# A change to a kernel

A Trainium2 kernel in Tile for eight cores. Each change is traced through the code before it is run; then its result is given, and at the end why.

## The inputs

From the reference program:

~~~python
D_MODEL = 1024
BATCH = 1
SEQ = 256
DEPTH = 2
HEAD_DIM = D_MODEL // 8
DILATED_CONFIGS = ((128, 1), (512, 4), (2048, 16))
N_GROUPS = len(DILATED_CONFIGS)
N_SLOT_HEADS = 4
N_ATTN_HEADS = N_GROUPS * N_SLOT_HEADS
QKV_WIDTH = 3 * N_ATTN_HEADS * HEAD_DIM
ATTN_WIDTH = N_SLOT_HEADS * HEAD_DIM
N_MEM = 256
N_MEM_HEADS = 4
MEM_WIDTH = N_MEM_HEADS * HEAD_DIM
N_FOURIER_GROUPS = 4
FOURIER_GROUP_DIM = HEAD_DIM
FOURIER_WIDTH = N_FOURIER_GROUPS * FOURIER_GROUP_DIM
MIX_WIDTH = ATTN_WIDTH + MEM_WIDTH
D_FF = ((8 * D_MODEL // 3 + 255) // 256) * 256
N_EXPERTS = 8
TOP_K = 2
D_FF_EXPERT = 7 * D_MODEL // 2
ALPHA = (2.0 * DEPTH) ** 0.25
BETA = (8.0 * DEPTH) ** -0.25
LN_EPS = 1e-5
NEG_INF = -1e30
N_EVEN = (DEPTH + 1) // 2
N_ODD = DEPTH // 2
kernel_name = "hybrid_dilated_fourier_memory_moe_encoder"
~~~

The reference program's inputs, by name, type and shape, before any split over the cores:

~~~text
x: bfloat16 [1, 256, 1024]
mem: bfloat16 [1, 256, 1024]
a_w_in: bfloat16 [1, 1024, 5120]
a_w_mem_kv: bfloat16 [1, 1024, 1024]
a_w_out: bfloat16 [1, 1024, 1024]
a_ln1_g: bfloat16 [1, 1024]
a_ln1_b: bfloat16 [1, 1024]
a_ffn_gate: bfloat16 [1, 1024, 2816]
a_ffn_up: bfloat16 [1, 1024, 2816]
a_ffn_down: bfloat16 [1, 2816, 1024]
a_ln2_g: bfloat16 [1, 1024]
a_ln2_b: bfloat16 [1, 1024]
b_w_in: bfloat16 [1, 1024, 1024]
b_fourier_g: bfloat16 [1, 4, 128]
b_w_mem_kv: bfloat16 [1, 1024, 1024]
b_w_out: bfloat16 [1, 1024, 1024]
b_ln1_g: bfloat16 [1, 1024]
b_ln1_b: bfloat16 [1, 1024]
b_router_w: bfloat16 [1, 1024, 8]
b_router_b: bfloat16 [1, 8]
b_moe_gate: bfloat16 [1, 8, 1024, 3584]
b_moe_up: bfloat16 [1, 8, 1024, 3584]
b_moe_down: bfloat16 [1, 8, 3584, 1024]
b_ln2_g: bfloat16 [1, 1024]
b_ln2_b: bfloat16 [1, 1024]
~~~

## The kernel

This version passes the check below. Parts that the changes do not touch are left out, as marked.

~~~python
import numpy as np
import concourse.bass as bass
from concourse import mybir
F32 = mybir.dt.float32
BF = mybir.dt.bfloat16
I32 = mybir.dt.int32
ALU = mybir.AluOpType
AF = mybir.ActivationFunctionType
AX = mybir.AxisListType
GROUPS = [list(range(8))]
ALL = ("core_a", "core_b", "hbm")
ALPHA = float(4.0 ** 0.25)
EPS = 1e-5
BIG = 1e34
def input_shard_spec():
    return {
        "a_ffn_gate": (None, None, ALL),
        "a_ffn_up": (None, None, ALL),
        "a_ffn_down": (None, ALL, None),
        "b_moe_gate": (None, ALL, None, None),
        "b_moe_up": (None, ALL, None, None),
        "b_moe_down": (None, ALL, None, None),
    }
def _bf16(a):
    import ml_dtypes
    return np.ascontiguousarray(a).astype(ml_dtypes.bfloat16)
def _constants():
    p = np.arange(128)
    ident = np.eye(128, dtype=np.float32)
# ... lines 30 to 71 left out
def kernel(tc, ins, outs):
# ... lines 73 to 76 left out
    cst_core_f = nc.inline_tensor(core_f_np, name="cst_core_f")
    V, A, P, S, G = nc.vector, nc.scalar, nc.tensor, nc.sync, nc.gpsimd
    pid = nc.partition_id()
    ismem = nc.snap((pid + 2) // 8, min_val=0, max_val=1)
    par = nc.snap(pid % 2, min_val=0, max_val=1)
    grp = nc.snap(pid % 4, min_val=0, max_val=3)
    half = nc.snap(pid // 4, min_val=0, max_val=1)
    from contextlib import ExitStack
    with ExitStack() as es:
        es.enter_context(tc.manual_schedule(engines={mybir.EngineType.SP, mybir.EngineType.Activation}))
        keep = es.enter_context(tc.sbuf_pool(name="keep", bufs=1))
        psp = es.enter_context(tc.psum_pool(name="psp", bufs=4))
        def pbig():
            return psp.tile([128, 512], F32, tag="big", name="pbig")
        def ph():
            return psp.tile([128, 512], F32, tag="h", name="ph")
        def phb():
            return psp.tile([128, 1024], BF, tag="h", name="phb")
        cmn = keep.tile([128, 1154], BF, name="cmn")
        cb = keep.tile([128, 1024], BF, name="cb")
        cf = keep.tile([128, 152], F32, name="cf")
# ... lines 98 to 102 left out
        BLK, XO = 24576, 6 * 24576 + 16384
        arena = es.enter_context(tc.sbuf_pool(name="arena", bufs=1))
        cur = {}
        def at(region, shape, dt, name):
            n = int(np.prod(shape[1:])) * (2 if dt == BF else 4)
            o = cur.get(region, region)
            cur[region] = o + (n + 31) // 32 * 32
            return arena.tile(shape, dt, name=name, offset=o)
        wg = [arena.tile([128, 8, 512], BF, name=f"wg{j}", offset=j * BLK) for j in range(4)]
        wu = [arena.tile([128, 8, 512], BF, name=f"wu{j}", offset=j * BLK + 8192) for j in range(4)]
        wd = [arena.tile([128, 4, 1024], BF, name=f"wd{j}", offset=j * BLK + 16384) for j in range(4)]
        R4, R5, R6, RX = 4 * BLK, 5 * BLK, 6 * BLK, XO + 8192
        gb = keep.tile([128, 72], F32, name="gb")
        ones = keep.tile([128, 128], F32, name="ones")
        V.memset(ones[:], 1.0 / 1024.0)
        zeros = keep.tile([128, 128], BF, name="zeros")
        V.memset(zeros[:], 0.0)
        epsc = keep.tile([128, 1], F32, name="epsc")
        V.memset(epsc[:], EPS)
        xres = keep.tile([128, 8, 32], F32, name="xres")
        k2T = keep.tile([128, 256], BF, name="k2T")
        v2 = keep.tile([128, 2, 128], BF, name="v2")
        w2in = at(XO, [128, 8, 256], BF, "w2in")
        w2out = at(XO, [128, 2, 1024], BF, "w2out")
        rw = keep.tile([128, 8, 8], BF, name="rw")
        rwf = keep.tile([128, 8, 8], F32, name="rwf")
        src = keep.tile([128, 8, 8, 32], BF, name="src")
        recv = keep.tile([128, 8, 256], BF, name="recv")
        every = keep.tile([128, 8, 256], BF, name="every")
        lgx = keep.tile([8, 8, 32], F32, name="lgx")
        lgs = keep.tile([8, 32], F32, name="lgs")
        pay = keep.tile([128, 256], BF, name="pay")
        zt = keep.tile([128, 8, 32], F32, name="zt")
        sq = keep.tile([128, 8, 32], F32, name="sq")
        st = keep.tile([128, 64], F32, name="st")
        ms = keep.tile([128, 64], F32, name="ms")
        tm = keep.tile([128, 64], F32, name="tm")
        queue = []
        def pump(n, after):
            for _ in range(min(n, len(queue))):
                for d in queue.pop(0)():
                    if after is not None:
                        tc.add_manual_dep(d.ins, after.ins.name, mybir.DependencyInfo(
                            mybir.DependencyClass.Sync, mybir.DependencyReason.DATA), reason="pace")
        def rsqrt(o, i):
            A.activation(out=o, in_=i, func=AF.Ln, bias=epsc[:, 0:1], scale=1.0)
            A.activation(out=o, in_=o, func=AF.Exp, scale=-0.5)
        def table(silu):
            A.preload_act_table_set("silu_and_others" if silu else "natural_log_exp_and_others")
        def a2a():
            with tc.collective(replica_groups=GROUPS, shared_outs=[recv[:]], sems=1) as cc:
                (sem,) = cc.sems
                inc = cc.remote_dma_broadcast_einops(
                    recv[:], src[:].rearrange("p s b t -> p s (b t)"), remote_sem=sem,
                    rearrange="R p S f -> S p R f")
                cc.wait_inc(sem, inc, acquire=[recv[:]])
        def ag(dst, s, pat="R p f -> S p R f"):
            with tc.collective(replica_groups=GROUPS, shared_outs=[dst], sems=1) as cc:
                (sem,) = cc.sems
                inc = cc.remote_dma_broadcast_einops(dst, s, remote_sem=sem, repeat=pat)
                cc.wait_inc(sem, inc, acquire=[dst])
        def agx(extra=False):
            dst = every[:].rearrange("p b (r t) -> p b r t", r=8)
            with tc.collective(replica_groups=GROUPS, shared_outs=[every[:], lgx[:]] if extra else [every[:]],
                               sems=2 if extra else 1) as cc:
                if extra:
                    inc2 = cc.remote_dma_broadcast_einops(lgx[:], lgs[:], remote_sem=cc.sems[1],
                                                          repeat="R p f -> S p R f")
                inc = cc.remote_dma_broadcast_einops(dst, pay[:, 0:256].rearrange("p (b t) -> p b t", b=8),
                                                     remote_sem=cc.sems[0], repeat="R p b t -> S p b R t")
                if extra:
                    cc.wait_inc(cc.sems[1], inc2, acquire=[lgx[:]])
                cc.wait_inc(cc.sems[0], inc, acquire=[every[:]])
        def layernorm(gi, bi, want_bf=True):
            ps = pbig()
            for r in range(8):
                P.matmul(ps[:, 0:256], lhsT=ident, rhs=recv[:, r, :], start=r == 0, stop=r == 7)
            zf = zt[:].rearrange("p b t -> p (b t)")
            V.scalar_tensor_tensor(out=zf, in0=xres[:].rearrange("p b t -> p (b t)"), scalar=ALPHA,
                                   in1=ps[:, 0:256], op0=ALU.mult, op1=ALU.add)
            A.activation(out=sq[:].rearrange("p b t -> p (b t)"), in_=zf, func=AF.Square)
            V.tensor_reduce(out=st[:, 0:32], in_=zt[:].rearrange("p b t -> p t b"), axis=AX.X, op=ALU.add)
            V.tensor_reduce(out=st[:, 32:64], in_=sq[:].rearrange("p b t -> p t b"), axis=AX.X, op=ALU.add)
            p2 = pbig()
            P.matmul(p2[:, 0:64], lhsT=ones[:], rhs=st[:], start=True, stop=True)
            V.tensor_copy(ms[:], p2[:, 0:64])
            V.tensor_tensor(out=tm[:, 0:32], in0=ms[:, 0:32], in1=ms[:, 0:32], op=ALU.mult)
            V.tensor_tensor(out=tm[:, 32:64], in0=ms[:, 32:64], in1=tm[:, 0:32], op=ALU.subtract)
            rsqrt(tm[:, 0:32], tm[:, 32:64])
            bc = lambda ap: ap.unsqueeze(1).to_broadcast([128, 8, 32])
            bg = lambda ap: ap.unsqueeze(2).to_broadcast([128, 8, 32])
            V.tensor_tensor(out=sq[:], in0=zt[:], in1=bc(ms[:, 0:32]), op=ALU.subtract)
            V.tensor_tensor(out=zt[:], in0=sq[:], in1=bc(tm[:, 0:32]), op=ALU.mult)
            V.tensor_tensor(out=sq[:], in0=zt[:], in1=bg(gb[:, gi * 8:gi * 8 + 8]), op=ALU.mult)
            last = None
            if want_bf:
                last = V.tensor_tensor(out=pay[:, 0:256].rearrange("p (b t) -> p b t", b=8), in0=sq[:],
                                in1=bg(gb[:, bi * 8:bi * 8 + 8]), op=ALU.add)
            V.tensor_tensor(out=xres[:], in0=sq[:], in1=bg(gb[:, bi * 8:bi * 8 + 8]), op=ALU.add)
            return last
        def final():
            fin = arena.tile([32, 1024], BF, name="fin", offset=2 * BLK)
            for j in range(2):
                pt = ph()
                for i in range(4):
                    b = 4 * j + i
                    P.transpose(pt[0:32, i * 128:(i + 1) * 128], xres[:, b, :], identf)
                if j == 0:
                    V.tensor_copy(fin[:, 0:512], pt[0:32, :])
                else:
                    A.activation(out=fin[:, 512:1024], in_=pt[0:32, :], func=AF.Copy)
            allf = arena.tile([32, 8, 1024], BF, name="allf", offset=BLK)
            ag(allf[:], fin[:])
            S.dma_start(out=outs[0][0].rearrange("(r p) d -> p r d", p=32), in_=allf[:])
        def evac_y(j, ps):
            o = src[:, :, 2 * j:2 * j + 2, :].rearrange("p s b t -> p b s t")
            i = ps[:].rearrange("p (b s t) -> p b s t", b=2, s=8)
            if j % 2 == 0:
                return V.tensor_copy(o, i)
            return A.activation(out=o, in_=i, func=AF.Copy)
        if True:
            xr = at(R4, [128, 2, 1024], BF, "xr")
            mr = at(R4, [128, 2, 1024], BF, "mr")
            wq = at(R4, [128, 8, 256], BF, "wq")
            wk = at(R4, [128, 8, 256], BF, "wk")
            wv = at(R4, [128, 8, 256], BF, "wv")
            wo = at(R5, [128, 2, 1024], BF, "wo")
            w2kv = at(R5, [128, 8, 256], BF, "w2kv")
            gr = at(R6, [72, 128], BF, "gr")
            V.memset(gr[:], 0.0)
            fg = at(R6, [128, 8, 352], BF, "fg")
            fu = at(R6, [128, 8, 352], BF, "fu")
            fd = at(RX, [128, 3, 1024], BF, "fd")
            table(False)
            win = ins["a_w_in"][0].rearrange("(c p) f -> p c f", p=128)
            wmk = ins["a_w_mem_kv"][0].rearrange("(c p) f -> p c f", p=128)
            S.dma_start(out=xr[:], in_=ins["x"][0].rearrange("(t p) d -> p t d", p=128))
            S.dma_start(out=cmn[:], in_=cst_common[:, :])
            S.dma_start(out=wq[:], in_=win[:, :, bass.ds(pid * 256 + ismem * 3072, 256)])
            S.dma_start(out=mr[:], in_=ins["mem"][0].rearrange("(t p) d -> p t d", p=128))
            S.dma_start(out=wk[:], in_=win[:, :, bass.ds(pid * 256 + 1536, 256)], cond=pid < 6,
                        bounds_check="skip_entire_dma")
            S.dma_start(out=wk[:], in_=wmk[:, :, bass.ds(par * 256, 256)], cond=pid >= 6,
                        bounds_check="skip_entire_dma")
            S.dma_start(out=cf[:], in_=cst_core_f[bass.ds(pid, 1), :, :].rearrange("o p f -> (o p) f"))
            S.dma_start(out=cb[:], in_=cst_core_b[bass.ds(pid, 1), :, :].rearrange("o p f -> (o p) f"))
            S.dma_start(out=wv[:], in_=win[:, :, bass.ds(pid * 256 + 3072, 256)], cond=pid < 6,
                        bounds_check="skip_entire_dma")
            S.dma_start(out=wv[:], in_=wmk[:, :, bass.ds(par * 256 + 512, 256)], cond=pid >= 6,
                        bounds_check="skip_entire_dma")
            S.dma_start(out=wo[:], in_=ins["a_w_out"][0, bass.ds(par * 256 + ismem * 512, 256), :].rearrange(
                "(c p) d -> p c d", p=128))
            mg = ins["b_moe_gate"][0, 0].rearrange("(c p) f -> p c f", p=128)
            mu = ins["b_moe_up"][0, 0].rearrange("(c p) f -> p c f", p=128)
            md = ins["b_moe_down"][0, 0].rearrange("(c p) d -> p c d", p=128)
            wkv = ins["b_w_mem_kv"][0].rearrange("(c p) f -> p c f", p=128)
            w2i = ins["b_w_in"][0].rearrange("(c p) f -> p c f", p=128)
            def dma(out, in_):
                return lambda: [S.dma_start(out=out, in_=in_)]
            def vectors():
                r = []
                for i, k in enumerate(("a_ln1_g", "a_ln1_b", "a_ln2_g", "a_ln2_b", "b_ln1_g", "b_ln1_b", "b_ln2_g",
                                       "b_ln2_b")):
                    r.append(S.dma_start(out=gr[i * 8:(i + 1) * 8, :], in_=ins[k][0].rearrange("(b p) -> b p", p=128)))
                r.append(S.dma_start(out=gr[64:65, 0:8], in_=ins["b_router_b"][:, :]))
                r.append(S.dma_start(out=gr[65:66, :], in_=ins["b_fourier_g"][0, bass.ds(grp, 1), :]))
                return r
            def pair(t, w, lo):
                return lambda: [S.dma_start(out=t[:, :, i * 128:(i + 1) * 128],
                                            in_=w[:, :, bass.ds(grp * 128 + i * 512, 128)]) for i in lo]
            def w2o():
                return [S.dma_start(out=w2out[:, i, :], in_=ins["b_w_out"][0, bass.ds(grp * 128 + i * 512, 128), :])
                        for i in range(2)]
            queue += [vectors,
                     dma(fg[:], ins["a_ffn_gate"][0].rearrange("(c p) f -> p c f", p=128)),
                     dma(fu[:], ins["a_ffn_up"][0].rearrange("(c p) f -> p c f", p=128)),
                     pair(w2kv, wkv, (0,)), pair(w2kv, wkv, (1,)),
                     dma(fd[:, 0:2, :], ins["a_ffn_down"][0, 0:256, :].rearrange("(c p) d -> p c d", p=128)),
                     dma(fd[0:96, 2, :], ins["a_ffn_down"][0, 256:352, :]),
                     pair(w2in, w2i, (0,)), pair(w2in, w2i, (1,)), w2o,
                     dma(rw[:], ins["b_router_w"][0].rearrange("(c p) e -> p c e", p=128))]
            def block(j):
                if j == 4:
                    for i in (4, 5, 6):
                        wg.append(arena.tile([128, 8, 512], BF, name=f"wg{i}", offset=i * BLK))
                        wu.append(arena.tile([128, 8, 512], BF, name=f"wu{i}", offset=i * BLK + 8192))
                        if i < 6:
                            wd.append(arena.tile([128, 4, 1024], BF, name=f"wd{i}", offset=i * BLK + 16384))
                q = [lambda: dma(wg[j][:], mg[:, :, j * 512:(j + 1) * 512])(),
                     lambda: dma(wu[j][:], mu[:, :, j * 512:(j + 1) * 512])()]
                if j < 6:
                    q.append(lambda: dma(wd[j][:], md[:, j * 4:(j + 1) * 4, :])())
                return q
            for j in range(4):
                queue += block(j)
            xmT = at(R5, [128, 2, 8, 256], BF, "xmT")
            for i, r in ((0, xr), (1, mr)):
                for t in range(2):
                    pt = phb()
                    for c in range(8):
                        P.transpose(pt[:, c * 128:(c + 1) * 128], r[:, t, c * 128:(c + 1) * 128], ident)
                    o = xmT[:, i, :, t * 128:(t + 1) * 128]
                    iv = pt[:].rearrange("p (c f) -> p c f", c=8)
                    if t == 0:
                        V.tensor_copy(o, iv)
                    else:
                        A.activation(out=o, in_=iv, func=AF.Copy)
            V.tensor_copy(xres[:], xmT[:, 0, :, bass.ds(pid * 32, 32)])
            qT = at(R5, [128, 2, 256], BF, "qT")
            kT = at(R5, [128, 2, 256], BF, "kT")
            vv = at(R5, [128, 2, 256], BF, "vv")
            pq = pbig()
            for h in range(2):
                for c in range(8):
                    P.matmul(pq[:, h * 256:(h + 1) * 256], lhsT=wq[:, c, h * 128:(h + 1) * 128],
                             rhs=xmT[:, 0, c, :], start=c == 0, stop=c == 7)
            A.activation(out=qT[:].rearrange("p h f -> p (h f)"), in_=pq[:], func=AF.Copy, scale=float(128 ** -0.5))
            pk = pbig()
            for h in range(2):
                for c in range(8):
                    P.matmul(pk[:, h * 256:(h + 1) * 256], lhsT=wk[:, c, h * 128:(h + 1) * 128],
                             rhs=xmT[:, bass.ds(ismem, 1), c, :].rearrange("p o f -> p (o f)"), start=c == 0, stop=c == 7)
            V.tensor_copy(kT[:].rearrange("p h f -> p (h f)"), pk[:])
            pv = pbig()
            for t in range(2):
                for c in range(8):
                    P.matmul(pv[:, t * 256:(t + 1) * 256],
                             lhsT=xmT[:, bass.ds(ismem, 1), c, t * 128:(t + 1) * 128].rearrange("p o f -> p (o f)"),
                             rhs=wv[:, c, :], start=c == 0, stop=c == 7)
            A.activation(out=vv[:].rearrange("p t f -> p (t f)"), in_=pv[:], func=AF.Copy)
            sc = at(R4, [128, 2, 2, 256], F32, "sc")
            pr = at(R5, [128, 2, 2, 256], BF, "pr")
            ml = at(R6, [128, 8], F32, "ml")
            nm = at(R6, [128, 4], F32, "nm")
            for t in range(2):
                s_ = pbig()
                for h in range(2):
                    P.matmul(s_[:, h * 256:(h + 1) * 256], lhsT=qT[:, h, t * 128:(t + 1) * 128], rhs=kT[:, h, :],
                             start=True, stop=True)
                for h in range(2):
                    V.scalar_tensor_tensor(out=sc[:, t, h, :], in0=cb[:, t * 256:(t + 1) * 256], scalar=cf[:, h:h + 1],
                                           in1=s_[:, h * 256:(h + 1) * 256], op0=ALU.mult, op1=ALU.add)
                V.tensor_reduce(out=ml[:, t * 2:t * 2 + 2], in_=sc[:, t, :, :], axis=AX.X, op=ALU.max)
                V.tensor_scalar(out=nm[:, t * 2:t * 2 + 2], in0=ml[:, t * 2:t * 2 + 2], scalar1=-1.0, scalar2=None,
                                op0=ALU.mult)
                for h in range(2):
                    k = t * 2 + h
                    last = A.activation(out=pr[:, t, h, :], in_=sc[:, t, h, :], func=AF.Exp, bias=nm[:, k:k + 1], scale=1.0,
                                 accum_out=ml[:, 4 + k:5 + k])
            mlx = at(R6, [128, 8, 8], F32, "mlx")
            pump(3, last)
            ag(mlx[:], ml[:])
            mm = at(R6, [128, 8, 4], F32, "mm")
            V.tensor_tensor(out=mm[:], in0=mlx[:, :, 0:4], in1=cf[:, 2:10].unsqueeze(2).to_broadcast([128, 8, 4]),
                            op=ALU.add)
            mx = at(R6, [128, 4], F32, "mx")
            V.tensor_reduce(out=mx[:], in_=mm[:].rearrange("p r k -> p k r"), axis=AX.X, op=ALU.max)
            ee = at(R6, [128, 9, 4], F32, "ee")
            V.tensor_tensor(out=ee[:, 0:8, :], in0=mm[:], in1=mx[:].unsqueeze(1).to_broadcast([128, 8, 4]),
                            op=ALU.subtract)
            V.tensor_tensor(out=ee[:, 8, :], in0=ml[:, 0:4], in1=mx[:], op=ALU.subtract)
            A.activation(out=ee[:].rearrange("p r k -> p (r k)"), in_=ee[:].rearrange("p r k -> p (r k)"), func=AF.Exp)
            V.tensor_tensor(out=mm[:], in0=ee[:, 0:8, :], in1=mlx[:, :, 4:8], op=ALU.mult)
            V.tensor_reduce(out=mx[:], in_=mm[:].rearrange("p r k -> p k r"), axis=AX.X, op=ALU.add)
            V.reciprocal(mx[:], mx[:])
            hw = at(R6, [128, 4], F32, "hw")
            V.tensor_tensor(out=hw[:], in0=ee[:, 8, :], in1=mx[:], op=ALU.mult)
            prT = at(R5, [128, 2, 2, 2, 128], BF, "prT")
            pt = phb()
            for t in range(2):
# ... lines 373 to 380 left out
                else:
                    A.activation(out=o, in_=iv, func=AF.Copy)
            po = ph()
            for t in range(2):
# ... lines 385 to 390 left out
            for k in range(4):
                if k % 2 == 0:
                    V.tensor_scalar(out=ob[:, k, :], in0=po[:, k * 128:(k + 1) * 128], scalar1=hw[:, k:k + 1],
                                    scalar2=None, op0=ALU.mult)
                else:
                    A.activation(out=ob[:, k, :], in_=po[:, k * 128:(k + 1) * 128], func=AF.Copy, scale=hw[:, k:k + 1])
            pt = phb()
            for t in range(2):
# ... lines 399 to 403 left out
            for j in range(4):
                py = pbig()
                for i in range(2):
                    for h in range(2):
                        b = 2 * j + i
                        P.matmul(py[:, i * 256:(i + 1) * 256], lhsT=wo[:, h, b * 128:(b + 1) * 128], rhs=oT[:, h, :],
                                 start=h == 0, stop=h == 1)
                last = evac_y(j, py)
            pump(4, last)
            a2a()
            pt = phb()
            P.transpose(pt[:, 0:72], gr[:], ident[0:72, 0:72])
            V.tensor_copy(gb[:], pt[:, 0:72])
            last = layernorm(0, 1)
            table(True)
            pump(7, last)
            agx()
            hs = at(RX, [128, 3, 256], F32, "hs")
            ha = at(RX, [128, 3, 256], BF, "ha")
            for f in range(3):
                m = 128 if f < 2 else 96
                pg = ph()
                for w, o in ((fg, 0), (fu, 256)):
                    for c in range(8):
                        P.matmul(pg[0:m, o:o + 256], lhsT=w[:, c, f * 128:f * 128 + m],
                                 rhs=every[:, c, :], start=c == 0, stop=c == 7)
                A.activation(out=hs[0:m, f, :], in_=pg[0:m, 0:256], func=AF.Silu)
                V.tensor_tensor(out=ha[0:m, f, :], in0=hs[0:m, f, :], in1=pg[0:m, 256:512], op=ALU.mult)
            for j in range(4):
                py = pbig()
                for i in range(2):
                    for f in range(3):
                        m = 128 if f < 2 else 96
                        b = 2 * j + i
                        P.matmul(py[:, i * 256:(i + 1) * 256], lhsT=fd[0:m, f, b * 128:(b + 1) * 128],
                                 rhs=ha[0:m, f, :], start=f == 0, stop=f == 2)
                last = evac_y(j, py)
            table(False)
            pump(2, last)
            a2a()
            pk = pbig()
            for c in range(8):
                P.matmul(pk[:, 0:256], lhsT=w2kv[:, c, 0:128], rhs=xmT[:, 1, c, :], start=c == 0, stop=c == 7)
            A.activation(out=k2T[:], in_=pk[:, 0:256], func=AF.Copy)
            pv = pbig()
            for t in range(2):
                for c in range(8):
                    P.matmul(pv[:, t * 128:(t + 1) * 128], lhsT=xmT[:, 1, c, t * 128:(t + 1) * 128],
                             rhs=w2kv[:, c, 128:256], start=c == 0, stop=c == 7)
            A.activation(out=v2[:].rearrange("p t f -> p (t f)"), in_=pv[:, 0:256], func=AF.Copy)
            V.tensor_copy(rwf[:], rw[:])
            last = layernorm(2, 3)
            pump(4, last)
            agx()
        cur[RX] = RX
        cur.pop(XO)
        if True:
            for j in (4, 5, 6):
                queue += block(j)
            pu = ph()
            for t in range(2):
                for c in range(8):
                    P.matmul(pu[:, t * 128:(t + 1) * 128], lhsT=every[:, c, t * 128:(t + 1) * 128],
                             rhs=w2in[:, c, 0:128], start=c == 0, stop=c == 7)
            pq = ph()
            for c in range(8):
                P.matmul(pq[:, 0:128], lhsT=w2in[:, c, 128:256],
                         rhs=every[:, c, bass.ds(half * 128, 128)], start=c == 0, stop=c == 7)
            un = at(RX, [128, 2, 128], BF, "un")
            for t in range(2):
                bs = at(RX, [128, 6], F32, f"bs{t}")
                mv = at(RX, [128, 2], F32, f"mv{t}")
                rs = at(RX, [128, 1], F32, f"rs{t}")
                V.bn_stats(out=bs[:], in_=pu[:, t * 128:(t + 1) * 128])
                V.bn_aggr(out=mv[:], in_=bs[:])
                rsqrt(rs[:], mv[:, 1:2])
                V.tensor_scalar(out=un[:, t, :], in0=pu[:, t * 128:(t + 1) * 128], scalar1=mv[:, 0:1],
                                scalar2=rs[:, 0:1], op0=ALU.subtract, op1=ALU.mult)
            q2T = at(RX, [128, 128], BF, "q2T")
            A.activation(out=q2T[:], in_=pq[:, 0:128], func=AF.Copy, scale=float(128 ** -0.5))
            ps2 = ph()
            P.matmul(ps2[:, 0:256], lhsT=q2T[:], rhs=k2T[:], start=True, stop=True)
            p1 = ph()
            for t in range(2):
                P.matmul(p1[:, 0:256], lhsT=un[:, t, :], rhs=cb[:, 512 + t * 256:512 + (t + 1) * 256],
                         start=t == 0, stop=t == 1)
            tt = at(RX, [128, 256], BF, "tt")
            A.activation(out=tt[:], in_=p1[:, 0:256], func=AF.Copy, scale=gb[:, 65:66])
            m2 = at(RX, [128, 1], F32, "m2")
            V.tensor_reduce(out=m2[:], in_=ps2[:, 0:256], axis=AX.X, op=ALU.max)
            V.tensor_scalar(out=m2[:], in0=m2[:], scalar1=-1.0, scalar2=None, op0=ALU.mult)
            p2e = at(RX, [128, 256], BF, "p2e")
            l2 = at(RX, [128, 1], F32, "l2")
            A.activation(out=p2e[:], in_=ps2[:, 0:256], func=AF.Exp, bias=m2[:, 0:1], scale=1.0, accum_out=l2[:, 0:1])
            V.reciprocal(l2[:], l2[:])
            p2n = at(RX, [128, 256], BF, "p2n")
            V.tensor_scalar(out=p2n[:], in0=p2e[:], scalar1=l2[:, 0:1], scalar2=None, op0=ALU.mult)
            pt = phb()
            for kc in range(2):
                P.transpose(pt[:, kc * 128:(kc + 1) * 128], p2n[:, kc * 128:(kc + 1) * 128], ident)
            p2T = at(RX, [128, 256], BF, "p2T")
            V.tensor_copy(p2T[:], pt[:, 0:256])
            pf = ph()
            P.matmul(pf[:, 0:128], lhsT=cd, rhs=tt[:, 0:128], start=True, stop=False)
            P.matmul(pf[:, 0:128], lhsT=nsd, rhs=tt[:, 128:256], start=False, stop=True)
            mixT = at(RX, [128, 2, 128], BF, "mixT")
            A.activation(out=mixT[:, 0, :], in_=pf[:, 0:128], func=AF.Copy)
            po = ph()
            for kc in range(2):
# ... lines 513 to 515 left out
            for j in range(2):
                py = pbig()
                for i in range(4):
                    b = 4 * j + i
                    for k in range(2):
                        P.matmul(py[:, i * 128:(i + 1) * 128], lhsT=w2out[:, k, b * 128:(b + 1) * 128],
                                 rhs=mixT[:, k, :], start=k == 0, stop=k == 1)
                o = src[:, bass.ds(half * 4, 4), 4 * j:4 * j + 4, :].rearrange("p s b t -> p b s t")
                iv = py[:].rearrange("p (b s t) -> p b s t", b=4, s=4)
                if j == 0:
                    V.tensor_copy(o, iv)
                else:
                    last = A.activation(out=o, in_=iv, func=AF.Copy)
            pump(3, last)
            a2a()
            last = layernorm(4, 5)
            pump(99, last)
            psm = ph()
            for b in range(8):
                P.matmul(psm[0:8, 32:64], lhsT=rwf[:, b, :], rhs=xres[:, b, :], start=b == 0, stop=b == 7)
            V.tensor_scalar(out=lgs[:], in0=psm[0:8, 32:64], scalar1=gb[0:8, 64:65],
                            scalar2=None, op0=ALU.add)
            agx(True)
            lgT = at(RX, [8, 256], F32, "lgT")
            V.tensor_copy(lgT[:].rearrange("p (r t) -> p r t", r=8), lgx[:])
            for t in range(2):
                P.transpose(psm[:, t * 8:(t + 1) * 8], lgT[:, t * 128:(t + 1) * 128], identf[0:8, 0:8])
            lg = at(RX, [128, 2, 8], F32, "lg")
            V.tensor_copy(lg[:].rearrange("p t e -> p (t e)"), psm[:, 0:16])
            x3 = src[:].rearrange("p s b t -> p (s b t)").rearrange("p (t f) -> p t f", t=2)
            for t in range(2):
                pt = psp.tile([128, 1024], BF, tag="big", name="pt")
                for b in range(8):
                    P.transpose(pt[:, b * 128:(b + 1) * 128], every[:, b, t * 128:(t + 1) * 128], ident)
                if t == 0:
                    A.activation(out=x3[:, t, :], in_=pt[:], func=AF.Copy)
                else:
                    V.tensor_copy(x3[:, t, :], pt[:])
# ... lines 554 to 557 left out
            V.tensor_tensor(out=el[:], in0=lg[:], in1=mx8[:, :, 0:1].to_broadcast([128, 2, 8]), op=ALU.subtract)
            A.activation(out=el[:].rearrange("p t e -> p (t e)"), in_=el[:].rearrange("p t e -> p (t e)"), func=AF.Exp)
            tk = at(RX, [128, 2, 8], F32, "tk")
            V.tensor_tensor(out=tk[:], in0=lg[:], in1=mx8[:, :, 1:2].to_broadcast([128, 2, 8]), op=ALU.is_ge)
            V.tensor_tensor(out=el[:], in0=el[:], in1=tk[:], op=ALU.mult)
            sm = at(RX, [128, 2], F32, "sm")
            V.tensor_reduce(out=sm[:], in_=el[:], axis=AX.X, op=ALU.add)
            V.reciprocal(sm[:], sm[:])
            ohb = cf[:, 10:18].unsqueeze(1).to_broadcast([128, 2, 8])
# ... lines 567 to 634 left out
            shaped = lambda ap: ap.shape_from_register(shp)
            def down(f):
                w = wd[f // 4][:, f % 4, :]
                for b in range(8):
                    P.matmul(shaped(yp[b // 2][:, (b % 2) * 256:(b % 2) * 256 + 256]),
                             lhsT=w[:, b * 128:(b + 1) * 128], rhs=shaped(act[(f // 2) % 3][:, f % 2, :]),
                             start=f == 0 and b % 2 == 0, stop=f == 27, skip_group_check=True)
            for it in range(14):
# ... lines 643 to 651 left out
                if it == 2:
                    wd.append(arena.tile([128, 4, 1024], BF, name="wd6", offset=0))
# ... lines 654 to 688 left out
~~~

## The check

Each version is built for the chip and then run in the instruction-level simulator with its race detector on. The run must end, and the outputs must be finite and agree with the reference within bounds. A version can fail by a data race, a semaphore race, a deadlock, NaN or inf, wrong values, a read of memory that it has not written, or a refusal by the build. The simulator fills memory that was never written with NaN and refuses most reads of bytes that still belong to an earlier tile. Tile gives a tile its slot at its first write; tiles of one tag take their slots in the order in which the code first writes them, while other ready work may be reordered; a deadlock over slots is found when the kernel is built.

## Change 1, to the kernel above

~~~diff
--- before.py
+++ after.py
@@ -173,16 +173,18 @@
                 if extra:
                     cc.wait_inc(cc.sems[1], inc2, acquire=[lgx[:]])
                 cc.wait_inc(cc.sems[0], inc, acquire=[every[:]])
-        def layernorm(gi, bi, want_bf=True):
+        def layernorm(gi, bi, want_bf=True, n=(0, 0)):
             ps = pbig()
             for r in range(8):
                 P.matmul(ps[:, 0:256], lhsT=ident, rhs=recv[:, r, :], start=r == 0, stop=r == 7)
             zf = zt[:].rearrange("p b t -> p (b t)")
-            V.scalar_tensor_tensor(out=zf, in0=xres[:].rearrange("p b t -> p (b t)"), scalar=ALPHA,
+            z = V.scalar_tensor_tensor(out=zf, in0=xres[:].rearrange("p b t -> p (b t)"), scalar=ALPHA,
                                    in1=ps[:, 0:256], op0=ALU.mult, op1=ALU.add)
+            pump(n[0], z)
             A.activation(out=sq[:].rearrange("p b t -> p (b t)"), in_=zf, func=AF.Square)
             V.tensor_reduce(out=st[:, 0:32], in_=zt[:].rearrange("p b t -> p t b"), axis=AX.X, op=ALU.add)
-            V.tensor_reduce(out=st[:, 32:64], in_=sq[:].rearrange("p b t -> p t b"), axis=AX.X, op=ALU.add)
+            z = V.tensor_reduce(out=st[:, 32:64], in_=sq[:].rearrange("p b t -> p t b"), axis=AX.X, op=ALU.add)
+            pump(n[1], z)
             p2 = pbig()
             P.matmul(p2[:, 0:64], lhsT=ones[:], rhs=st[:], start=True, stop=True)
             V.tensor_copy(ms[:], p2[:, 0:64])
@@ -240,18 +242,21 @@
             S.dma_start(out=cmn[:], in_=cst_common[:, :])
             S.dma_start(out=wq[:], in_=win[:, :, bass.ds(pid * 256 + ismem * 3072, 256)])
             S.dma_start(out=mr[:], in_=ins["mem"][0].rearrange("(t p) d -> p t d", p=128))
-            S.dma_start(out=wk[:], in_=win[:, :, bass.ds(pid * 256 + 1536, 256)], cond=pid < 6,
-                        bounds_check="skip_entire_dma")
-            S.dma_start(out=wk[:], in_=wmk[:, :, bass.ds(par * 256, 256)], cond=pid >= 6,
-                        bounds_check="skip_entire_dma")
-            S.dma_start(out=cf[:], in_=cst_core_f[bass.ds(pid, 1), :, :].rearrange("o p f -> (o p) f"))
+            def either(t, a, b, between):
+                i1 = S.dma_start(out=t, in_=a, cond=pid < 6, bounds_check="skip_entire_dma")
+                between()
+                i2 = S.dma_start(out=t, in_=b, cond=pid >= 6, bounds_check="skip_entire_dma")
+                tc.declare_no_dep(i2.ins, i1.ins, reason="only one of the two runs")
+                return i1
+            def reads(mm, load):
+                tc.add_manual_dep(mm.ins, load.ins.name, mybir.DependencyInfo(
+                    mybir.DependencyClass.Sync, mybir.DependencyReason.DATA), reason="either load")
+            wk_a = either(wk[:], win[:, :, bass.ds(pid * 256 + 1536, 256)], wmk[:, :, bass.ds(par * 256, 256)],
+                   lambda: S.dma_start(out=cf[:], in_=cst_core_f[bass.ds(pid, 1), :, :].rearrange("o p f -> (o p) f")))
             S.dma_start(out=cb[:], in_=cst_core_b[bass.ds(pid, 1), :, :].rearrange("o p f -> (o p) f"))
-            S.dma_start(out=wv[:], in_=win[:, :, bass.ds(pid * 256 + 3072, 256)], cond=pid < 6,
-                        bounds_check="skip_entire_dma")
-            S.dma_start(out=wv[:], in_=wmk[:, :, bass.ds(par * 256 + 512, 256)], cond=pid >= 6,
-                        bounds_check="skip_entire_dma")
-            S.dma_start(out=wo[:], in_=ins["a_w_out"][0, bass.ds(par * 256 + ismem * 512, 256), :].rearrange(
-                "(c p) d -> p c d", p=128))
+            wv_a = either(wv[:], win[:, :, bass.ds(pid * 256 + 3072, 256)], wmk[:, :, bass.ds(par * 256 + 512, 256)],
+                   lambda: S.dma_start(out=wo[:], in_=ins["a_w_out"][0, bass.ds(par * 256 + ismem * 512, 256), :].rearrange(
+                       "(c p) d -> p c d", p=128)))
             mg = ins["b_moe_gate"][0, 0].rearrange("(c p) f -> p c f", p=128)
             mu = ins["b_moe_up"][0, 0].rearrange("(c p) f -> p c f", p=128)
             md = ins["b_moe_down"][0, 0].rearrange("(c p) d -> p c d", p=128)
@@ -259,28 +264,27 @@
             w2i = ins["b_w_in"][0].rearrange("(c p) f -> p c f", p=128)
             def dma(out, in_):
                 return lambda: [S.dma_start(out=out, in_=in_)]
-            def vectors():
-                r = []
-                for i, k in enumerate(("a_ln1_g", "a_ln1_b", "a_ln2_g", "a_ln2_b", "b_ln1_g", "b_ln1_b", "b_ln2_g",
-                                       "b_ln2_b")):
-                    r.append(S.dma_start(out=gr[i * 8:(i + 1) * 8, :], in_=ins[k][0].rearrange("(b p) -> b p", p=128)))
-                r.append(S.dma_start(out=gr[64:65, 0:8], in_=ins["b_router_b"][:, :]))
-                r.append(S.dma_start(out=gr[65:66, :], in_=ins["b_fourier_g"][0, bass.ds(grp, 1), :]))
-                return r
+            for i, k in enumerate(("a_ln1_g", "a_ln1_b", "a_ln2_g", "a_ln2_b", "b_ln1_g", "b_ln1_b", "b_ln2_g",
+                                   "b_ln2_b")):
+                S.dma_start(out=gr[i * 8:(i + 1) * 8, :], in_=ins[k][0].rearrange("(b p) -> b p", p=128))
+            S.dma_start(out=gr[64:65, 0:8], in_=ins["b_router_b"][:, :])
+            S.dma_start(out=gr[65:66, :], in_=ins["b_fourier_g"][0, bass.ds(grp, 1), :])
             def pair(t, w, lo):
                 return lambda: [S.dma_start(out=t[:, :, i * 128:(i + 1) * 128],
                                             in_=w[:, :, bass.ds(grp * 128 + i * 512, 128)]) for i in lo]
             def w2o():
                 return [S.dma_start(out=w2out[:, i, :], in_=ins["b_w_out"][0, bass.ds(grp * 128 + i * 512, 128), :])
                         for i in range(2)]
-            queue += [vectors,
-                     dma(fg[:], ins["a_ffn_gate"][0].rearrange("(c p) f -> p c f", p=128)),
-                     dma(fu[:], ins["a_ffn_up"][0].rearrange("(c p) f -> p c f", p=128)),
-                     pair(w2kv, wkv, (0,)), pair(w2kv, wkv, (1,)),
-                     dma(fd[:, 0:2, :], ins["a_ffn_down"][0, 0:256, :].rearrange("(c p) d -> p c d", p=128)),
-                     dma(fd[0:96, 2, :], ins["a_ffn_down"][0, 256:352, :]),
-                     pair(w2in, w2i, (0,)), pair(w2in, w2i, (1,)), w2o,
-                     dma(rw[:], ins["b_router_w"][0].rearrange("(c p) e -> p c e", p=128))]
+            def halves(t, w):
+                return [dma(t[:, c:c + 4, :], w[:, c:c + 4, :]) for c in (0, 4)]
+            fgv = ins["a_ffn_gate"][0].rearrange("(c p) f -> p c f", p=128)
+            fuv = ins["a_ffn_up"][0].rearrange("(c p) f -> p c f", p=128)
+            queue += halves(fg, fgv) + halves(fu, fuv) + [
+                dma(fd[:, 0:2, :], ins["a_ffn_down"][0, 0:256, :].rearrange("(c p) d -> p c d", p=128)),
+                dma(fd[0:96, 2, :], ins["a_ffn_down"][0, 256:352, :]),
+                pair(w2kv, wkv, (0,)), pair(w2kv, wkv, (1,)),
+                pair(w2in, w2i, (0,)), pair(w2in, w2i, (1,)), w2o,
+                dma(rw[:], ins["b_router_w"][0].rearrange("(c p) e -> p c e", p=128))]
             def block(j):
                 if j == 4:
                     for i in (4, 5, 6):
@@ -288,10 +292,13 @@
                         wu.append(arena.tile([128, 8, 512], BF, name=f"wu{i}", offset=i * BLK + 8192))
                         if i < 6:
                             wd.append(arena.tile([128, 4, 1024], BF, name=f"wd{i}", offset=i * BLK + 16384))
-                q = [lambda: dma(wg[j][:], mg[:, :, j * 512:(j + 1) * 512])(),
-                     lambda: dma(wu[j][:], mu[:, :, j * 512:(j + 1) * 512])()]
+                q = []
+                for t, w in ((wg, mg), (wu, mu)):
+                    for c in (0, 4):
+                        q.append(lambda t=t, w=w, c=c: dma(t[j][:, c:c + 4, :], w[:, c:c + 4, j * 512:(j + 1) * 512])())
                 if j < 6:
-                    q.append(lambda: dma(wd[j][:], md[:, j * 4:(j + 1) * 4, :])())
+                    for i in (0, 2):
+                        q.append(lambda i=i: dma(wd[j][:, i:i + 2, :], md[:, j * 4 + i:j * 4 + i + 2, :])())
                 return q
             for j in range(4):
                 queue += block(j)
@@ -320,15 +327,16 @@
             pk = pbig()
             for h in range(2):
                 for c in range(8):
-                    P.matmul(pk[:, h * 256:(h + 1) * 256], lhsT=wk[:, c, h * 128:(h + 1) * 128],
-                             rhs=xmT[:, bass.ds(ismem, 1), c, :].rearrange("p o f -> p (o f)"), start=c == 0, stop=c == 7)
+                    reads(P.matmul(pk[:, h * 256:(h + 1) * 256], lhsT=wk[:, c, h * 128:(h + 1) * 128],
+                                   rhs=xmT[:, bass.ds(ismem, 1), c, :].rearrange("p o f -> p (o f)"),
+                                   start=c == 0, stop=c == 7), wk_a)
             V.tensor_copy(kT[:].rearrange("p h f -> p (h f)"), pk[:])
             pv = pbig()
             for t in range(2):
                 for c in range(8):
-                    P.matmul(pv[:, t * 256:(t + 1) * 256],
-                             lhsT=xmT[:, bass.ds(ismem, 1), c, t * 128:(t + 1) * 128].rearrange("p o f -> p (o f)"),
-                             rhs=wv[:, c, :], start=c == 0, stop=c == 7)
+                    reads(P.matmul(pv[:, t * 256:(t + 1) * 256],
+                                   lhsT=xmT[:, bass.ds(ismem, 1), c, t * 128:(t + 1) * 128].rearrange("p o f -> p (o f)"),
+                                   rhs=wv[:, c, :], start=c == 0, stop=c == 7), wv_a)
             A.activation(out=vv[:].rearrange("p t f -> p (t f)"), in_=pv[:], func=AF.Copy)
             sc = at(R4, [128, 2, 2, 256], F32, "sc")
             pr = at(R5, [128, 2, 2, 256], BF, "pr")
@@ -350,7 +358,7 @@
                     last = A.activation(out=pr[:, t, h, :], in_=sc[:, t, h, :], func=AF.Exp, bias=nm[:, k:k + 1], scale=1.0,
                                  accum_out=ml[:, 4 + k:5 + k])
             mlx = at(R6, [128, 8, 8], F32, "mlx")
-            pump(3, last)
+            pump(2, last)
             ag(mlx[:], ml[:])
             mm = at(R6, [128, 8, 4], F32, "mm")
             V.tensor_tensor(out=mm[:], in0=mlx[:, :, 0:4], in1=cf[:, 2:10].unsqueeze(2).to_broadcast([128, 8, 4]),
@@ -366,7 +374,8 @@
             V.tensor_reduce(out=mx[:], in_=mm[:].rearrange("p r k -> p k r"), axis=AX.X, op=ALU.add)
             V.reciprocal(mx[:], mx[:])
             hw = at(R6, [128, 4], F32, "hw")
-            V.tensor_tensor(out=hw[:], in0=ee[:, 8, :], in1=mx[:], op=ALU.mult)
+            last = V.tensor_tensor(out=hw[:], in0=ee[:, 8, :], in1=mx[:], op=ALU.mult)
+            pump(2, last)
             prT = at(R5, [128, 2, 2, 2, 128], BF, "prT")
             pt = phb()
             for t in range(2):
@@ -409,14 +418,14 @@
                         P.matmul(py[:, i * 256:(i + 1) * 256], lhsT=wo[:, h, b * 128:(b + 1) * 128], rhs=oT[:, h, :],
                                  start=h == 0, stop=h == 1)
                 last = evac_y(j, py)
-            pump(4, last)
+            pump(2, last)
             a2a()
             pt = phb()
             P.transpose(pt[:, 0:72], gr[:], ident[0:72, 0:72])
             V.tensor_copy(gb[:], pt[:, 0:72])
-            last = layernorm(0, 1)
+            last = layernorm(0, 1, n=(2, 1))
             table(True)
-            pump(7, last)
+            pump(3, last)
             agx()
             hs = at(RX, [128, 3, 256], F32, "hs")
             ha = at(RX, [128, 3, 256], BF, "ha")
@@ -427,7 +436,8 @@
                     for c in range(8):
                         P.matmul(pg[0:m, o:o + 256], lhsT=w[:, c, f * 128:f * 128 + m],
                                  rhs=every[:, c, :], start=c == 0, stop=c == 7)
-                A.activation(out=hs[0:m, f, :], in_=pg[0:m, 0:256], func=AF.Silu)
+                last = A.activation(out=hs[0:m, f, :], in_=pg[0:m, 0:256], func=AF.Silu)
+                pump(2, last)
                 V.tensor_tensor(out=ha[0:m, f, :], in0=hs[0:m, f, :], in1=pg[0:m, 256:512], op=ALU.mult)
             for j in range(4):
                 py = pbig()
@@ -452,8 +462,8 @@
                              rhs=w2kv[:, c, 128:256], start=c == 0, stop=c == 7)
             A.activation(out=v2[:].rearrange("p t f -> p (t f)"), in_=pv[:, 0:256], func=AF.Copy)
             V.tensor_copy(rwf[:], rw[:])
-            last = layernorm(2, 3)
-            pump(4, last)
+            last = layernorm(2, 3, n=(2, 1))
+            pump(2, last)
             agx()
         cur[RX] = RX
         cur.pop(XO)
@@ -477,7 +487,7 @@
                 V.bn_stats(out=bs[:], in_=pu[:, t * 128:(t + 1) * 128])
                 V.bn_aggr(out=mv[:], in_=bs[:])
                 rsqrt(rs[:], mv[:, 1:2])
-                V.tensor_scalar(out=un[:, t, :], in0=pu[:, t * 128:(t + 1) * 128], scalar1=mv[:, 0:1],
+                last = V.tensor_scalar(out=un[:, t, :], in0=pu[:, t * 128:(t + 1) * 128], scalar1=mv[:, 0:1],
                                 scalar2=rs[:, 0:1], op0=ALU.subtract, op1=ALU.mult)
             q2T = at(RX, [128, 128], BF, "q2T")
             A.activation(out=q2T[:], in_=pq[:, 0:128], func=AF.Copy, scale=float(128 ** -0.5))
@@ -488,7 +498,9 @@
                 P.matmul(p1[:, 0:256], lhsT=un[:, t, :], rhs=cb[:, 512 + t * 256:512 + (t + 1) * 256],
                          start=t == 0, stop=t == 1)
             tt = at(RX, [128, 256], BF, "tt")
-            A.activation(out=tt[:], in_=p1[:, 0:256], func=AF.Copy, scale=gb[:, 65:66])
+            pump(2, last)
+            last = A.activation(out=tt[:], in_=p1[:, 0:256], func=AF.Copy, scale=gb[:, 65:66])
+            pump(1, last)
             m2 = at(RX, [128, 1], F32, "m2")
             V.tensor_reduce(out=m2[:], in_=ps2[:, 0:256], axis=AX.X, op=ALU.max)
             V.tensor_scalar(out=m2[:], in0=m2[:], scalar1=-1.0, scalar2=None, op0=ALU.mult)
@@ -497,10 +509,11 @@
             A.activation(out=p2e[:], in_=ps2[:, 0:256], func=AF.Exp, bias=m2[:, 0:1], scale=1.0, accum_out=l2[:, 0:1])
             V.reciprocal(l2[:], l2[:])
             p2n = at(RX, [128, 256], BF, "p2n")
-            V.tensor_scalar(out=p2n[:], in0=p2e[:], scalar1=l2[:, 0:1], scalar2=None, op0=ALU.mult)
+            last = V.tensor_scalar(out=p2n[:], in0=p2e[:], scalar1=l2[:, 0:1], scalar2=None, op0=ALU.mult)
             pt = phb()
             for kc in range(2):
                 P.transpose(pt[:, kc * 128:(kc + 1) * 128], p2n[:, kc * 128:(kc + 1) * 128], ident)
+            pump(1, last)
             p2T = at(RX, [128, 256], BF, "p2T")
             V.tensor_copy(p2T[:], pt[:, 0:256])
             pf = ph()
@@ -526,15 +539,15 @@
                     V.tensor_copy(o, iv)
                 else:
                     last = A.activation(out=o, in_=iv, func=AF.Copy)
-            pump(3, last)
+            pump(2, last)
             a2a()
-            last = layernorm(4, 5)
-            pump(99, last)
+            layernorm(4, 5, n=(2, 2))
             psm = ph()
             for b in range(8):
                 P.matmul(psm[0:8, 32:64], lhsT=rwf[:, b, :], rhs=xres[:, b, :], start=b == 0, stop=b == 7)
-            V.tensor_scalar(out=lgs[:], in0=psm[0:8, 32:64], scalar1=gb[0:8, 64:65],
+            last = V.tensor_scalar(out=lgs[:], in0=psm[0:8, 32:64], scalar1=gb[0:8, 64:65],
                             scalar2=None, op0=ALU.add)
+            pump(99, last)
             agx(True)
             lgT = at(RX, [8, 256], F32, "lgT")
             V.tensor_copy(lgT[:].rearrange("p (r t) -> p r t", r=8), lgx[:])
~~~

### Trace

1. The hunks in order.
- `layernorm` gains `n=(0, 0)`, with a pump after the `zf` write and one after the second `st` reduce.
- `either` issues the two conditional loads of `wk` and of `wv`, with `cf` or `wo` between them, and calls `declare_no_dep` on the pair. `reads` adds manual edges.
- The `gr` loads leave the queue and are issued directly.
- `fg` and `fu` are loaded in halves over c. `fd` moves ahead of `w2kv`.
- `block` yields four half loads of `wg`/`wu` and two of `wd`.
- The `pk` and `pv` matmuls are wrapped in `reads`.
- Pump counts and places change: after the scores, `hw`, `evac_y`, `layernorm(0, 1)`, Silu, `layernorm(2, 3)`, `un`, `tt`, `p2n`, `src` and `lgs`. `pump(99, last)` moves from after the third layernorm to after `lgs`.

2. Does every queued load come before its first reader in the code? The initial queue is fg0, fg1, fu0, fu1, fd01, fd2, w2kv0, w2kv1, w2in0, w2in1, w2o, rw, which is 12 entries. Blocks 0 to 3 add 6 each, making 36.
- `pump(2, last)` after the scores takes fg0 and fg1. The `hw` pump takes fu0 and fu1. The pump after `evac_y` takes fd01 and fd2.
- `layernorm(0, 1, n=(2, 1))` takes w2kv0, w2kv1 and w2in0. `pump(3, last)` takes w2in1, w2o and rw.

The FFN reads `fg`, `fu` and `fd` after that. `w2kv` is read after the second `a2a()`, `rw` by `V.tensor_copy(rwf[:], rw[:])`, and `w2in`/`w2out` later still. All 12 are traced before their readers.

3. The remaining trips.
- Silu pumps 2 at f=0, 1 and 2, so all six entries of block 0.
- `pump(2, last)` after the FFN takes both halves of wg1. `layernorm(2, 3, n=(2, 1))` takes both halves of wu1 and wd1's first half. The next `pump(2, last)` takes wd1's second half and wg2's first, leaving 11.
- Blocks 4, 5 and 6 add 6+6+4, so 27.
- The pumps 2, 1, 1, 2 take wg2b, wu2a; wu2b; wd2a; wd2b, wg3a. That leaves 21.
- `layernorm(4, 5, n=(2, 2))` takes wg3b, wu3a, wu3b and wd3a. `pump(99, last)` takes the other 17: wd3b and 16 from blocks 4 to 6.

The queue is empty before the expert loop, so no weight tile loaded through it is read untouched.

4. Do the halves cover their tiles? `for c in (0, 4)` writes `[:, c:c + 4, :]`, covering 0..7 of 8. For `wd`, i=0 and 2 write `[:, i:i + 2, :]` from `md[:, j * 4 + i:j * 4 + i + 2, :]`. At j=0 these are rows 0–1 and 2–3; at j=5, rows 20–21 and 22–23. The lambdas bind `t=t, w=w, c=c` and `i=i`, while `j` is the function's own argument. The inner call gives `dma(...)()`, a list, which is what `for d in queue.pop(0)()` needs. `halves` stores callables from `dma`, also right. `wg[4]` to `wg[6]` are appended in `block(4)` before any lambda runs.

5. Does an arena overlap become unsafe? Block 4 begins at 98304 = R4, block 5 at 122880 = R5, block 6 at 147456 = R6. These are written only by `pump(99)`, now later than before. Their old tiles have last readers earlier in the code: `xmT` and `w2kv` in the `k2T`/`v2` matmuls, `gr` in its transpose, `fg` and `fu` in the FFN. wu6 ends at 155648+8192 = 163840 = XO, where `w2in` starts. Blocks 0 to 3 end at 98304. An early block 0 load in the Silu loop therefore touches none of R4, R5, R6 or RX. `fd` at RX is still loaded before the reset `cur[RX] = RX`. No offset changed, so each region keeps its release edges.

6. Can a pump edge close a cycle on the in-order SP queue? At each place `after` is an instruction already traced, among them:
- `z` from the scalar_tensor_tensor, then the tensor_reduce;
- Silu `last`, traced after the matmuls on `fg` and `fu`, whose loads were issued on SP earlier;
- the t=1 `un` result, needing only `pu`, from `w2in` and `every`;
- `tt`, then `p2n`, then the ACT evacuation into `src`;
- `lgs`, needing `rwf`, `xres` and `gb`.

None of these waits for a load behind it on SP. `lgs` in particular needs no block 3 or later weight. The pump before `tt` uses the old `last` from `un`, not `tt` itself. No cycle forms.

7. The `gr` loads. `V.memset(gr[:], 0.0)` precedes them in the code, and ten DMAs write rows 0–63, `gr[64:65, 0:8]` and `gr[65:66, :]`. The memset-to-load overlap is a tracked dependency. The transpose reads 72 rows, all zeroed or loaded, so `gb` is defined, including column 65. Losing the pacing edge removes no data edge.

8. `either` is the delicate place. Formerly the second load of `wk` waited for the first; now `tc.declare_no_dep(i2.ins, i1.ins, ...)` removes that. The Trainium skill states that two DMAs on one queue are not ordered in completion, so issue order supplies nothing between these two writes. Can both write? The conditions are `pid < 6` and `pid >= 6` with `skip_entire_dma`. At pid 0 and 5 only i1 moves bytes; at pid 6 and 7 only i2. The write sets are never both non-empty on one core.

9. Does a reader then wait for whichever load ran? A later full overwrite by i2 can hide i1 from the readers' tracked dependencies. On pid 0–5 a matmul ordered only after the skipped i2 would race with i1's data. The manual edge answers: `reads(P.matmul(... lhsT=wk ...), wk_a)` runs for all 16 `pk` matmuls (h=0,1; c=0..7), and `wv_a` for all 16 `pv` matmuls. The argument order matches `pump`: waiting instruction first, producer's name second. `wk` is the stationary operand, so its load must be covered by the edge on the matmul. The edge is put on the `P.matmul` call that names `wk`. No other printed line reads `wk` or `wv`. On pid 6 and 7 the ordinary dependency on i2 serves.

10. Could a semaphore wait be met by the wrong load? The skill warns that two in-flight DMAs sharing one semaphore can fill each other's count. Tile assigns the semaphores, and both i1 and i2 are separate prerequisites here. No printed line makes a hand-written wait on them. Whether the race detector counts a skipped load as a write is not shown by the code.

11. PSUM and operands. No PSUM tile is added or reordered. `ph`/`pbig` first writes keep their order, and the pumps between a matmul and its reader only put work on SP. `psm` is still read at columns 32:64 after eight matmuls, then rewritten at 0:16. `hw` and `lgs` only gain a Python name.

12. Collectives. `agx(True)` still follows `lgs`, and `pay` is still written inside `layernorm(4, 5)`. Dropping its return value loses only a pacing anchor, replaced by `lgs`. Lines 643–651 and the rest of the expert loop are left out, but they receive the same tiles, all but `wd6` fully issued before them.

13. No fault was found. The riskiest access is the unordered pair of conditional writes to `wk` and `wv`. The exclusive conditions close the write side, and `reads(..., wk_a)` and `reads(..., wv_a)` close the read side. The residual risk is a race report on a skipped load. The forecast is that the version passes.

Verdict before the run: it passes the check (chance of passing: 80 in 100).

### Result

The version passed the check.

## Why change 1 passed

A near version failed with a data race:

~~~text
concourse.bass_interp.WorkerRaceCondition: Worker process crashed during simulation: 1 (exit code 1), 2 (exit code 1), 3 (exit code 1), 4 (exit code 1), 5 (exit code 1), 6 (exit code 1)
Worker 1 raised bass_rust.RaceCondition: Single-core race (core 0)
READ(wk_229) without proper synchronization with prior op WRITE(wk_229) that updates DMAHW4_88 to 16, but this READ only waited on DMAHW4_88 >= 0. The prior op is SDMA packets on HWDGE queue of SP (qSPDynamicHW) engines 0,1,2,3,4,5,6,7,8,9,10,11,12,13,14,15 (#4 on engine 0).
[cut]
~~~

From that version to this one:

~~~diff
--- before.py
+++ after.py
@@ -248,8 +248,12 @@
                 i2 = S.dma_start(out=t, in_=b, cond=pid >= 6, bounds_check="skip_entire_dma")
                 tc.declare_no_dep(i2.ins, i1.ins, reason="only one of the two runs")
-            either(wk[:], win[:, :, bass.ds(pid * 256 + 1536, 256)], wmk[:, :, bass.ds(par * 256, 256)],
+                return i1
+            def reads(mm, load):
+                tc.add_manual_dep(mm.ins, load.ins.name, mybir.DependencyInfo(
+                    mybir.DependencyClass.Sync, mybir.DependencyReason.DATA), reason="either load")
+            wk_a = either(wk[:], win[:, :, bass.ds(pid * 256 + 1536, 256)], wmk[:, :, bass.ds(par * 256, 256)],
                    lambda: S.dma_start(out=cf[:], in_=cst_core_f[bass.ds(pid, 1), :, :].rearrange("o p f -> (o p) f")))
             S.dma_start(out=cb[:], in_=cst_core_b[bass.ds(pid, 1), :, :].rearrange("o p f -> (o p) f"))
-            either(wv[:], win[:, :, bass.ds(pid * 256 + 3072, 256)], wmk[:, :, bass.ds(par * 256 + 512, 256)],
+            wv_a = either(wv[:], win[:, :, bass.ds(pid * 256 + 3072, 256)], wmk[:, :, bass.ds(par * 256 + 512, 256)],
                    lambda: S.dma_start(out=wo[:], in_=ins["a_w_out"][0, bass.ds(par * 256 + ismem * 512, 256), :].rearrange(
                        "(c p) d -> p c d", p=128)))
@@ -324,13 +328,14 @@
             for h in range(2):
                 for c in range(8):
-                    P.matmul(pk[:, h * 256:(h + 1) * 256], lhsT=wk[:, c, h * 128:(h + 1) * 128],
-                             rhs=xmT[:, bass.ds(ismem, 1), c, :].rearrange("p o f -> p (o f)"), start=c == 0, stop=c == 7)
+                    reads(P.matmul(pk[:, h * 256:(h + 1) * 256], lhsT=wk[:, c, h * 128:(h + 1) * 128],
+                                   rhs=xmT[:, bass.ds(ismem, 1), c, :].rearrange("p o f -> p (o f)"),
+                                   start=c == 0, stop=c == 7), wk_a)
             V.tensor_copy(kT[:].rearrange("p h f -> p (h f)"), pk[:])
             pv = pbig()
             for t in range(2):
                 for c in range(8):
-                    P.matmul(pv[:, t * 256:(t + 1) * 256],
-                             lhsT=xmT[:, bass.ds(ismem, 1), c, t * 128:(t + 1) * 128].rearrange("p o f -> p (o f)"),
-                             rhs=wv[:, c, :], start=c == 0, stop=c == 7)
+                    reads(P.matmul(pv[:, t * 256:(t + 1) * 256],
+                                   lhsT=xmT[:, bass.ds(ismem, 1), c, t * 128:(t + 1) * 128].rearrange("p o f -> p (o f)"),
+                                   rhs=wv[:, c, :], start=c == 0, stop=c == 7), wv_a)
             A.activation(out=vv[:].rearrange("p t f -> p (t f)"), in_=pv[:], func=AF.Copy)
             sc = at(R4, [128, 2, 2, 256], F32, "sc")
~~~

The change lets the two conditional loads of `wk` (and of `wv`) go without an order between them: `tc.declare_no_dep(i2.ins, i1.ins, ...)`. That is the place that could most easily have broken. The second load overwrites the whole tile in program order, so a reader's automatic dependency reaches only i2. Before the change i2 waited for i1, so waiting for i2 covered both. With that link gone, something must order each reader after i1. `reads(P.matmul(...), wk_a)` does so on all 16 `pk` matmuls, and `wv_a` on all 16 `pv` matmuls.

The near version has the same `declare_no_dep` but neither `return i1` nor `reads`. Its message names a READ of `wk_229` that "only waited on DMAHW4_88 >= 0" against a WRITE that takes that semaphore to 16, on core 0. There `pid < 6` holds, so the load that moves data is i1, and the only printed readers of `wk` are the `pk` matmuls. The workers named, 1 to 6, are consistent with cores 0 to 5 if worker n runs core n-1; only worker 1's core is printed.

The write side holds because `pid < 6` and `pid >= 6` exclude each other. The deciding rule comes from the message: a reader must be ordered after the load that wrote its bytes, by a wait for it or for something that itself waited for it. The Trainium skill's DMA page agrees that queue order does not give completion.

The trace in hindsight. Step 9 decided it: i2's overwrite hides i1 from the readers, and the manual edges restore the wait. The near version's message bears this out.

Step 3 holds where it says "That leaves 21": 27 less 2, 1, 1 and 2 is 21, so that number stands, and 21 less 4 is the 17 it gives. The counts of 36, 11 and 27 also recount. 

The open doubt of steps 10 and 13, whether a skipped load is reported as a second write, is settled for the simulator by the pass. The check runs no version on a chip. Step 9's claim that tracking drops i1 was an inference; the message now supports it. Step 12 rested on left-out lines of the expert loop.

To carry over. When a change removes the order between two conditional loads into one tile, check that every reader is ordered after each load that may have run, since the dependency on the later overwrite no longer covers the earlier one.
